# Deeper software pipeline for the attention branch probabilities: eight probability slots sharing memory with the transposed compressed probabilities, longer transpose and value lags, and compressed scaling moved to GpSimd

A Trainium2 kernel in raw Bass, reviewed for correctness before it was run.

## The reference

~~~python
import math
import jax, jax.numpy as jnp
from jax import lax
import numpy as np
D_MODEL = 1024
BATCH = 1
SEQ = 512
DEPTH = 2
N_A = DEPTH // 2
N_B = DEPTH - N_A
RET_HEADS = 4
RET_DK = D_MODEL // RET_HEADS
RET_DV = 2 * RET_DK
RET_CHUNK = 128
RET_ROT_BASE = 10000.0
NSA_HEADS = 16
NSA_GROUPS = 4
NSA_HD = D_MODEL // NSA_HEADS
NSA_REP = NSA_HEADS // NSA_GROUPS
L_CMP = 32
CMP_STRIDE = 16
L_SLC = 64
N_SELECT = 16
WINDOW = 512
CMP_HIDDEN = 4 * NSA_HD
Q_BLOCK = 128
ROPE_THETA = 500000.0
ROPE_DIMS = NSA_HD // 4
D_FF = -(-(8 * D_MODEL) // (3 * 256)) * 256
EPS = 1e-6
NEG = -1e30
BIG = 1e9
kernel_name = 'yoco_retnet_nsa_hybrid'
def rmsnorm(x, g):
    xf = x.astype(jnp.float32)
    y = xf * lax.rsqrt(jnp.mean(xf * xf, axis=-1, keepdims=True) + EPS)
    return (y * g.astype(jnp.float32)).astype(x.dtype)
def apply_rotary(x, freqs):
    n = freqs.shape[0]
    pos = jnp.arange(x.shape[1], dtype=jnp.float32)
    ang = pos[:, None] * freqs[None, :]
    cos = jnp.cos(ang)[None, :, None, :]
    sin = jnp.sin(ang)[None, :, None, :]
    xf = x.astype(jnp.float32)
    x1 = xf[..., :n]
    x2 = xf[..., n:2 * n]
    out = jnp.concatenate([x1 * cos - x2 * sin, x1 * sin + x2 * cos, xf[..., 2 * n:]], axis=-1)
    return out.astype(x.dtype)
def partial_rope_freqs():
    return ROPE_THETA ** (-jnp.arange(0, ROPE_DIMS, 2, dtype=jnp.float32) / ROPE_DIMS)
def swiglu(h, w_in, w_out):
    g, u = jnp.split(h @ w_in, 2, axis=-1)
    return (jax.nn.silu(g) * u) @ w_out
def retention(h, w_in, gn, w_out):
    B, T, _ = h.shape
    Hh, dk, dv, C = RET_HEADS, RET_DK, RET_DV, RET_CHUNK
    n = T // C
    q, k, v, g = jnp.split(h @ w_in, [Hh * dk, 2 * Hh * dk, 2 * Hh * dk + Hh * dv], axis=-1)
    freqs = 1.0 / (RET_ROT_BASE ** jnp.linspace(0.0, 1.0, dk // 2, dtype=jnp.float32))
    q = apply_rotary(q.reshape(B, T, Hh, dk), freqs).astype(jnp.float32)
    k = apply_rotary(k.reshape(B, T, Hh, dk), freqs).astype(jnp.float32) * (dk ** -0.5)
    v = v.reshape(B, T, Hh, dv).astype(jnp.float32)
    def chunks(a):
        return a.reshape(B, n, C, Hh, a.shape[-1]).transpose(1, 0, 3, 2, 4)
    qc, kc, vc = chunks(q), chunks(k), chunks(v)
    log_g = jnp.log1p(-jnp.exp2(-5.0 - jnp.arange(Hh, dtype=jnp.float32)))
    idx = jnp.arange(C, dtype=jnp.float32)
    diff = idx[:, None] - idx[None, :]
    decay = jnp.where(diff >= 0, jnp.exp(log_g[:, None, None] * jnp.maximum(diff, 0.0)), 0.0)
    scores = jnp.einsum('nbhid,nbhjd->nbhij', qc, kc) * decay
    inner = jnp.einsum('nbhij,nbhjv->nbhiv', scores, vc)
    q_decay = jnp.exp(log_g[:, None] * (idx + 1.0))[:, :, None]
    k_decay = jnp.exp(log_g[:, None] * (C - 1.0 - idx))[:, :, None]
    chunk_decay = jnp.exp(log_g * C)[:, None, None]
    def step(state, xs):
        qi, ki, vi = xs
        cross = jnp.einsum('bhid,bhdv->bhiv', qi, state) * q_decay
        state = state * chunk_decay + jnp.einsum('bhjd,bhjv->bhdv', ki * k_decay, vi)
        return state, cross
    _, cross = lax.scan(step, jnp.zeros((B, Hh, dk, dv), jnp.float32), (qc, kc, vc))
    o = (inner + cross).transpose(1, 0, 3, 2, 4).reshape(B, T, Hh, dv)
    mu = jnp.mean(o, axis=-1, keepdims=True)
    var = jnp.mean(jnp.square(o - mu), axis=-1, keepdims=True)
    o = ((o - mu) * lax.rsqrt(var + EPS)).reshape(B, T, Hh * dv) * gn.astype(jnp.float32)
    y = (jax.nn.silu(g.astype(jnp.float32)) * o).astype(h.dtype)
    return y @ w_out
def nsa_shared_kv(x, kv_norm, w_kv, cmp_pos_k, cmp_pos_v, cmp_w1_k, cmp_w2_k, cmp_w1_v, cmp_w2_v):
    B, T, _ = x.shape
    G, d = NSA_GROUPS, NSA_HD
    hk = rmsnorm(x, kv_norm)
    k_c, v_c, k_s, v_s, k_w, v_w = [a.reshape(B, T, G, d) for a in jnp.split(hk @ w_kv, 6, axis=-1)]
    freqs = partial_rope_freqs()
    k_c = apply_rotary(k_c, freqs)
    k_s = apply_rotary(k_s, freqs)
    k_w = apply_rotary(k_w, freqs)
    n_cmp = (T - L_CMP) // CMP_STRIDE + 1
    idx = np.arange(n_cmp)[:, None] * CMP_STRIDE + np.arange(L_CMP)[None, :]
    def compress(a, pos, w1, w2):
        blocks = a[:, idx] + pos[None, None, :, None, :]
        blocks = blocks.transpose(0, 1, 3, 2, 4).reshape(B, n_cmp, G, L_CMP * d)
        return jax.nn.gelu(blocks @ w1) @ w2
    ck = compress(k_c, cmp_pos_k, cmp_w1_k, cmp_w2_k)
    cv = compress(v_c, cmp_pos_v, cmp_w1_v, cmp_w2_v)
    pad = ((0, 0), (WINDOW, 0), (0, 0), (0, 0))
    return (ck, cv, k_s.transpose(0, 2, 1, 3), v_s.transpose(0, 2, 1, 3),
            jnp.pad(k_w, pad), jnp.pad(v_w, pad))
def nsa_attention(h, w_in, w_out, shared):
    ck, cv, ks_all, vs_all, kw_pad, vw_pad = shared
    B, T, _ = h.shape
    H, G, R, d = NSA_HEADS, NSA_GROUPS, NSA_REP, NSA_HD
    nb = T // Q_BLOCK
    n_cmp = ck.shape[1]
    n_slc = T // L_SLC
    n_sel = min(N_SELECT, n_slc)
    proj = h @ w_in
    q = apply_rotary(proj[..., :H * d].reshape(B, T, H, d), partial_rope_freqs()) * (d ** -0.5)
    gates = jax.nn.sigmoid(proj[..., H * d:].astype(jnp.float32))
    q = q.reshape(B, nb, Q_BLOCK, G, R, d).transpose(1, 0, 2, 3, 4, 5)
    gates = gates.reshape(B, nb, Q_BLOCK, G, R, 3).transpose(1, 0, 2, 3, 4, 5)
    cmp_end = jnp.arange(n_cmp) * CMP_STRIDE + L_CMP - 1
    cs = np.arange(n_cmp)[:, None] * CMP_STRIDE
    ss = np.arange(n_slc)[None, :] * L_SLC
    overlap = np.clip(np.minimum(cs + L_CMP, ss + L_SLC) - np.maximum(cs, ss), 0, None) / CMP_STRIDE
    overlap = jnp.asarray(overlap, dtype=jnp.float32)
    slc_ids = jnp.arange(n_slc)
    gather = jax.vmap(jax.vmap(lambda a, i: a[i]))
    def block(xs):
        bi, qb, gb = xs
        t = bi * Q_BLOCK + jnp.arange(Q_BLOCK)
        s = jnp.einsum('bqgrd,bngd->bgrqn', qb, ck, preferred_element_type=jnp.float32)
        valid = cmp_end[None, :] <= t[:, None]
        p_c = jax.nn.softmax(jnp.where(valid, s, NEG), axis=-1) * jnp.any(valid, axis=-1)[:, None]
        o_c = jnp.einsum('bgrqn,bngd->bqgrd', p_c.astype(cv.dtype), cv)
        imp = jnp.einsum('bgqn,ns->bgqs', jnp.sum(p_c, axis=2), overlap)
        cur = t // L_SLC
        forced = (slc_ids[None, :] == 0) | (slc_ids[None, :] == cur[:, None]) | (slc_ids[None, :] == cur[:, None] - 1)
        causal_blk = slc_ids[None, :] * L_SLC <= t[:, None]
        imp = jnp.where(forced, BIG, jnp.where(causal_blk, imp, NEG))
        _, sel = lax.top_k(imp, n_sel)
        tok = (sel[..., None] * L_SLC + jnp.arange(L_SLC)).reshape(B, G, Q_BLOCK, n_sel * L_SLC)
        ks = gather(ks_all, tok)
        vs = gather(vs_all, tok)
        s = jnp.einsum('bqgrd,bgqkd->bgrqk', qb, ks, preferred_element_type=jnp.float32)
        p_s = jax.nn.softmax(jnp.where(tok[:, :, None] <= t[None, None, None, :, None], s, NEG), axis=-1)
        o_s = jnp.einsum('bgrqk,bgqkd->bqgrd', p_s.astype(vs.dtype), vs)
        kw = lax.dynamic_slice_in_dim(kw_pad, bi * Q_BLOCK, WINDOW + Q_BLOCK, axis=1)
        vw = lax.dynamic_slice_in_dim(vw_pad, bi * Q_BLOCK, WINDOW + Q_BLOCK, axis=1)
        spos = bi * Q_BLOCK - WINDOW + jnp.arange(WINDOW + Q_BLOCK)
        dist = t[:, None] - spos[None, :]
        wmask = (dist >= 0) & (dist < WINDOW) & (spos[None, :] >= 0)
        s = jnp.einsum('bqgrd,bsgd->bgrqs', qb, kw, preferred_element_type=jnp.float32)
        p_w = jax.nn.softmax(jnp.where(wmask, s, NEG), axis=-1)
        o_w = jnp.einsum('bgrqs,bsgd->bqgrd', p_w.astype(vw.dtype), vw)
        o = gb[..., 0:1] * o_c + gb[..., 1:2] * o_s + gb[..., 2:3] * o_w
        return o.astype(h.dtype)
    o = lax.map(block, (jnp.arange(nb), q, gates))
    o = o.transpose(1, 0, 2, 3, 4, 5).reshape(B, T, H * d)
    return o @ w_out
def setup_inputs(seed: int = 0) -> dict:
    key = jax.random.key(seed)
    ks = jax.random.split(key, 20)
    f32 = jnp.float32
    ret_in = 2 * RET_HEADS * RET_DK + 2 * RET_HEADS * RET_DV
    nsa_in = NSA_HEADS * NSA_HD + 3 * NSA_HEADS
    def w(k, shape, fan_in):
        return jax.random.normal(k, shape, f32) * (fan_in ** -0.5)
    def gain(k, shape):
        return 1.0 + 0.05 * jax.random.normal(k, shape, f32)
    return {
        'x': jax.random.normal(ks[0], (BATCH, SEQ, D_MODEL), f32),
        'norms': gain(ks[1], (DEPTH, 4, D_MODEL)),
        'ret_w_in': w(ks[2], (N_A, D_MODEL, ret_in), D_MODEL),
        'ret_gn': gain(ks[3], (N_A, RET_HEADS * RET_DV)),
        'ret_w_out': w(ks[4], (N_A, RET_HEADS * RET_DV, D_MODEL), RET_HEADS * RET_DV),
        'nsa_w_in': w(ks[5], (N_B, D_MODEL, nsa_in), D_MODEL),
        'nsa_w_out': w(ks[6], (N_B, NSA_HEADS * NSA_HD, D_MODEL), NSA_HEADS * NSA_HD),
        'kv_norm': gain(ks[7], (D_MODEL,)),
        'w_kv': w(ks[8], (D_MODEL, 6 * NSA_GROUPS * NSA_HD), D_MODEL),
        'cmp_pos_k': 0.1 * jax.random.normal(ks[9], (L_CMP, NSA_HD), f32),
        'cmp_pos_v': 0.1 * jax.random.normal(ks[10], (L_CMP, NSA_HD), f32),
        'cmp_w1_k': w(ks[11], (L_CMP * NSA_HD, CMP_HIDDEN), L_CMP * NSA_HD),
        'cmp_w2_k': w(ks[12], (CMP_HIDDEN, NSA_HD), CMP_HIDDEN),
        'cmp_w1_v': w(ks[13], (L_CMP * NSA_HD, CMP_HIDDEN), L_CMP * NSA_HD),
        'cmp_w2_v': w(ks[14], (CMP_HIDDEN, NSA_HD), CMP_HIDDEN),
        'ffn_w_in': w(ks[15], (DEPTH, D_MODEL, 2 * D_FF), D_MODEL),
        'ffn_w_out': w(ks[16], (DEPTH, D_FF, D_MODEL), D_FF),
    }
def reference(x, norms, ret_w_in, ret_gn, ret_w_out, nsa_w_in, nsa_w_out, kv_norm, w_kv,
              cmp_pos_k, cmp_pos_v, cmp_w1_k, cmp_w2_k, cmp_w1_v, cmp_w2_v, ffn_w_in, ffn_w_out):
    shared = None
    for layer in range(DEPTH):
        h = rmsnorm(x, norms[layer, 0])
        if layer < N_A:
            m = retention(h, ret_w_in[layer], ret_gn[layer], ret_w_out[layer])
        else:
            m = nsa_attention(h, nsa_w_in[layer - N_A], nsa_w_out[layer - N_A], shared)
        x = x + rmsnorm(m, norms[layer, 1])
        f = swiglu(rmsnorm(x, norms[layer, 2]), ffn_w_in[layer], ffn_w_out[layer])
        x = x + rmsnorm(f, norms[layer, 3])
        if layer == N_A - 1:
            shared = nsa_shared_kv(x, kv_norm, w_kv, cmp_pos_k, cmp_pos_v,
                                   cmp_w1_k, cmp_w2_k, cmp_w1_v, cmp_w2_v)
    return x
_drawn_inputs = setup_inputs
def setup_inputs(seed=0):
    import zlib
    import numpy as np
    out = dict(_drawn_inputs(seed))
    spreads = {}
    factors = {'cmp_pos_k': 4.803}
    for name, (base, spread) in spreads.items():
        noise = np.random.default_rng([zlib.crc32(name.encode()), seed]).standard_normal(out[name].shape)
        drawn = base * np.exp(spread * noise) if base else spread * noise
        out[name] = __import__('jax').numpy.asarray(drawn.astype(out[name].dtype))
    for name, factor in factors.items():
        out[name] = (out[name] * factor).astype(out[name].dtype)
    return out
~~~

## The kernel before

This version passed the check below.

Parts that the change does not touch are left out, as marked.

~~~python
from contextlib import ExitStack
import numpy as np
import concourse.bass as bass
from concourse import mybir
F32 = mybir.dt.float32
F32R = mybir.dt.float32r
BF16 = mybir.dt.bfloat16
ALU = mybir.AluOpType
ACT = mybir.ActivationFunctionType
AX = mybir.AxisListType
P = 128
D = 1024
T = 512
TT = T // P
KD = D // P
W = 512
RH, DK, DV = 4, 256, 512
NH, NG, REP, HD = 16, 4, 4, 64
FF = 2816
FJ = FF // 256
KF = FF // P
NCMP = 31
CB = 32
LP = 16
ROT = 8
EPS = 1e-6
NEG = -1e30
RAW = 8
RING = 4
U_RET = 0
U_RO = U_RET + RH * 3 * KD
U_FI = [U_RO + 2 * 16, 0]
U_FO = [U_FI[0] + FJ * KD, 0]
U_KV = U_FO[0] + 2 * KF
U_Q0 = U_KV + 3 * KD
U_Q1 = U_Q0 + KD
U_CMP = U_Q1 + KD
U_NO = U_CMP + LP
U_FI[1] = U_NO + 2 * KD
U_FO[1] = U_FI[1] + FJ * KD
U_END = U_FO[1] + 2 * KF
SET_A, SET_B = 0, 4
# ... lines 43 to 77 left out
def yoco_kernel(nc, x, norms, ret_w_in, ret_w_out, nsa_w_in, nsa_w_out, w_kv,
                cmp_w1_k, cmp_w2_k, cmp_w1_v, cmp_w2_v, ffn_w_in, ffn_w_out, feature_columns,
                c_ret, c_decay, c_causal, c_small, out):
    with ExitStack() as ctx:
        def sb(name, shape, dt=F32, stack=ctx):
            return stack.enter_context(nc.sbuf_tensor(name, shape, dt))
        def sem(name):
            return ctx.enter_context(nc.semaphore(name))
# ... lines 86 to 109 left out
        at += 2 * TT * ROT
        cmask = small[:, at:at + TT * CB].rearrange("p (t n) -> p t n", t=TT)
        at += TT * CB
        some = small[:, at:at + TT]
        at += TT
# ... lines 115 to 133 left out
        with ExitStack() as s:
            kvT = sb("kvT", [P, 2, KD, T], F32R, s)
            hT_n = sb("hT_n", [P, 2, KD, T], F32R, s)
            kT2 = sb("kT2", [P, 2, NG, 2, T], F32R, s)
            v_all = sb("v_all", [P, 2, TT, NG * HD], F32, s)
            cv_bd = sb("cv_bd", [P, NG, REP, HD], F32, s)
            ck2 = sb("ck2", [P, 2, NG, CB], F32R, s)
            w2k = sb("w2k", [P, 2, 2, HD], F32, s)
            w2v = sb("w2v", [P, 2, HD], F32, s)
            gates = sb("gates", [P, TT, NH, 3], F32, s)
            with ExitStack() as s2:
                gate_T = sb("gate_T", [P, T], F32, s2)
            nmax = sb("nmax", [P, 128], F32, s)
            lsum = sb("lsum", [P, 128], F32, s)
            linv = sb("linv", [P, 128], F32, s)
            cst = sb("cst", [P, 4, TT, NH], F32, s)
            with ExitStack() as s2:
                cT = sb("cT", [P, 8, T], F32, s2)
            with ExitStack() as s2:
                qs = sb("qs", [P, TT, 8, 2, HD], F32R, s2)
            with ExitStack() as s2:
                prob = sb("prob", [P, 4, W], F32, s2)
                cprobT = sb("cprobT", [P, NG, T], F32, s2)
            sb("over_cT", [P, 8 * T], F32, s)
            rope_t = sb("rope_t", [P, 4, TT * 8 * ROT], F32, s)
            shifted_o = rope_t[:, 0:2, :].rearrange("p n (k q) -> p n k q", k=2)
            gwhi = sb("gwhi", [P, KD, 48], F32R, s)
            gwlo = sb("gwlo", [P, KD, 48], F32R, s)
        with ExitStack() as s:
            kd = sb("kd", [P, 2, TT, NG, 2, 2 * HD], F32R, s)
        with ExitStack() as s:
            qT2 = sb("qT2", [P, NH, T], F32R, s)
            with ExitStack() as s2:
                ckz = sb("ckz", [P, 2, NG, REP, P], F32R, s2)
            pT0 = sb("pT0", [P, 2, TT, 2, P], F32R, s)
            with ExitStack() as s2:
                cprob = sb("cprob", [P, TT, W], F32, s2)
            pT2 = sb("pT2", [P, 2, TT, 2, P], F32R, s)
            v_hl = sb("v_hl", [P, 2, TT, NG, 2 * HD], F32R, s)
            with ExitStack() as s2:
                bT = sb("bT", [P, 2, 2, LP, 124], F32R, s2)
            sb("over_kT2", [P, 2 * NG * 2 * T], F32, s)
            pT1 = sb("pT1", [P, 2, TT, 2, P], F32R, s)
            pT = [pT0, pT1, pT2]
# ... lines 178 to 181 left out
        hid_k = work[:, 1, 0:248].rearrange("p (h n) -> p h n", h=2)
        hid_rep = work[:, 2:4, :].rearrange("p h (g r n) -> p h g r n", g=NG, r=REP)
        v_tok0 = work[:, 0:4, :]
        k_tok = work[:, 4:8, :].rearrange("p (c a) (b n) -> p c (a b) n", c=2, b=2)
# ... lines 186 to 188 left out
        ps = ctx.enter_context(nc.psum_tensor("ps", [P, 8, W], F32))
        names = """consts_in tables_in gain_in nsa_in w_hi w_lo w_used
            norm_sq norm_std norm_rstd normed hT_psum hT_hi hT_lo
            tile_out post_sq post_base post_std post_rstd post_gain x_ready masks casts
            rot_prod rot_sum qk_hi qk_lo v_hi v_lo s_full s_dec s_hi s_lo
            g_silu o_full o_copied o_bn o_mv o_var o_std o_rstd o_cent y_done yT_psum yT_hi yT_lo
            ff_silu ff_a ff_hi ff_lo
            kv_v kv_k rope_prod rope_done kd_hi kd_lo gw_hi gw_lo gate_full gate_done
            tp_full tp_act tp_dve shifted b_hi b_lo q_copied qs_hi qs_lo
            gate_sig gate_T_full hid_done hid_T_full hid_k_done rep_zero rep_done ckz_zero ckz_done cT_full cT_act cT_dve ck_full ck_hi ck_lo cv_full cv_done
            v_hl_hi v_hl_lo
            cs_full cs_masked cs_max cs_sub cs_exp cs_sum cs_inv cs_coef cs_scaled cs_tp cs_pT oc_full oc_done
            sc_full max_done exp_done l_inv p_scaled pt_full pt_hi pt_lo pv_done o_shifted o_part o_done
            oT_hi oT_lo stored""".split()
        S = {n: sem(n) for n in names}
        x_in = [sem(f"x_in{t}") for t in range(TT)]
        raw_in = [sem(f"raw_in{i}") for i in range(RAW)]
        block = ctx.enter_context(nc.Block())
        T_LAG, V_LAG = 3, 5
        C_STEP = 3
        def where(n):
            ig, u = divmod(n, 8)
            return *block_of(ig), (u // 2) % 2, 2 * (u // 4) + u % 2
        def block_of(ig):
            return (3, 0, 2, 1)[ig % TT], ig // TT
        def block_end(n, late):
            ig, rest = divmod(n - V_LAG - 1 - late, 8)
            return ig - 1 if rest == 0 and ig >= 1 else None
        def splits_after(j, k):
            if j > 0:
                return k + 1 if k + 1 < KD else None
            return {0: 0, 4: 1, 5: 2, 6: 3}.get(k)
        def plus(c, it, per):
            return c if it is None else c + it * per
        @block.sync
        def _(sp):
            def load(u, src, it=None, per=0, cols=1):
                if u >= RAW or it is not None:
                    sp.wait_ge(S["w_lo"], plus(u - RAW + 1, it, per))
                dst = raw[:, u % RAW, :]
                if cols > 1:
                    dst = dst.rearrange("p (c n) -> p c n", c=cols)
# ... lines 231 to 276 left out
            sp.wait_ge(S["stored"], 64)
        @block.gpsimd
        def _(pool):
            def gain_load(i):
                layer, n = i // 2, 1 + 2 * (i % 2)
                pool.dma_start(gain_row[:], norms[layer, n:n + 1, :].broadcast_to([P, D])).then_inc(S["gain_in"], 16)
            pool.wait_ge(x_in[TT - 1], 16)
            pool.dma_start(rot_tab[:].rearrange("p a b -> p (a b)"), c_ret).then_inc(S["tables_in"], 16)
# ... lines 285 to 287 left out
            pool.wait_ge(S["consts_in"], 32)
            nc.gpsimd.tensor_copy(ident_b[:], ident).then_inc(S["y_done"], 1)
            with pool.Fori(0, RH) as h:
                for t in range(TT):
                    pool.wait_ge(S["o_copied"], h * 4 + (t + 1))
                    pool.wait_ge(S["o_rstd"], h + 1)
                    pool.nop(nofuse=True)
                    nc.gpsimd.tensor_scalar(work[:, 4 + t, :], work[:, 4 + t, :], mv[:, t, 0:1], gvar[:, 2, t:t + 1],
                                            ALU.subtract, ALU.mult).then_inc(S["o_cent"], 1)
                for t in range(TT):
                    pool.wait_ge(S["g_silu"], h * 4 + (t + 1))
                    pool.wait_ge(S["o_cent"], h * 4 + (t + 2))
                    nc.gpsimd.tensor_tensor(y[:, t, bass.ds(h * DV, DV)], work[:, 4 + t, :], gate_r[:, t, :],
                                            ALU.mult).then_inc(S["y_done"], 1)
            pool.wait_ge(S["x_ready"], 4)
            gain_load(1)
# ... lines 304 to 307 left out
            pool.dma_start(w2v[:, :, :], cmp_w2_v.rearrange("(h p) d -> p h d", p=P)).then_inc(S["nsa_in"], 16)
            pool.dma_start(gw[:], nsa_w_in[0].rearrange("(k p) n -> p k n", p=P)[:, :, NH * HD:NH * HD + 48]
                           ).then_inc(S["nsa_in"], 16)
            pool.wait_ge(S["tp_act"], 4)
# ... lines 312 to 315 left out
            pool.wait_ge(S["gate_full"], 1)
            nc.gpsimd.memset(ckz[:].bitcast(F32), 0.0).then_inc(S["ckz_zero"], 1)
            pool.wait_ge(S["qs_lo"], 4)
            nc.gpsimd.memset(hid_rep[:], 0.0).then_inc(S["rep_zero"], 1)
            for b in range(2):
                pool.wait_ge(S["v_hl_hi"], b + 1)
                nc.gpsimd.tensor_tensor(v_hl[:, b, :, :, HD:].rearrange("p t g d -> p (t g) d"),
                                        v_all[:, b].rearrange("p t (g d) -> p (t g) d", d=HD),
                                        v_hl[:, b, :, :, 0:HD].bitcast(F32).rearrange("p t g d -> p (t g) d"),
                                        ALU.subtract).then_inc(S["v_hl_lo"], 1)
            pool.wait_ge(S["ckz_zero"], 1)
            pool.wait_ge(S["ck_lo"], 1)
            for part in range(2):
                for r in range(REP):
                    nc.gpsimd.tensor_copy(ckz[:, part, :, r, r * CB:r * CB + NCMP],
                                          ck2[:, part, :, 0:NCMP].bitcast(F32)).then_inc(S["ckz_done"], 1)
            for i in range(TT):
                sc = cprob[:, i, :].rearrange("p (h n) -> p h n", h=NH)
                pool.wait_ge(S["cs_max"], i + 1)
                nc.gpsimd.tensor_tensor(sc, sc, cst[:, 0, i, :].unsqueeze(2).broadcast_to([P, NH, CB]), ALU.subtract
                                        ).then_inc(S["cs_sub"], 1)
            for n in range(128 + V_LAG + 4):
                ig = block_end(n, 2)
                if ig is not None:
                    i, g = block_of(ig)
                    o = o_T[:, 2 * g:2 * g + 2, i * P:(i + 1) * P]
                    pool.wait_ge(S["o_shifted"], 2 * (ig + 1))
                    pool.wait_ge(S["oc_done"], KD)
                    nc.gpsimd.tensor_tensor(o, o, shifted_o[:, ig % 2], ALU.add).then_inc(S["o_part"], 1)
                if n < 128:
                    i, g, b, r = where(n)
                    w = (i + 1) * P
                    h = g * REP + r
                    pool.wait_ge(S["l_inv"], n + 1)
                    nc.gpsimd.tensor_scalar(prob[:, n % 4, 0:w], prob[:, n % 4, 0:w], linv[:, n:n + 1],
                                            gates[:, i, h, 1 + b:2 + b], ALU.mult, ALU.mult
                                            ).then_inc(S["p_scaled"], 1)
            pool.wait_ge(S["x_ready"], 12)
            gain_load(3)
        @block.scalar
        def _(act):
            A = nc.scalar.activation
            def hi(u, it=None, per=0):
                act.wait_ge(raw_in[u % RAW], plus(16 * (u // RAW + 1), it, 16 * (per // RAW)))
                if u >= RING:
                    act.wait_ge(S["w_used"], plus(u - 3, it, per))
                A(whi[:, u % RING, :], raw[:, u % RAW, :], ACT.Copy).then_inc(S["w_hi"], 1)
            def x_squares(j, t):
                A(normed_v[:, t, :], xs[:, t, :], ACT.Square, scale=D ** -0.5, accum_out=means[:, j, t:t + 1]
                  ).then_inc(S["norm_sq"], 1)
                act.wait_ge(S["norm_sq"], 4 * j + t + 1)
                A(std[:, j, t:t + 1], means[:, j, t:t + 1], ACT.Sqrt, bias=eps[:, 0:1]).then_inc(S["norm_std"], 1)
            def hT_hi(j, dests, u):
                if j == 0:
                    act.wait_ge(S["consts_in"], 32)
                else:
                    hi(u)
                for k in range(KD):
# ... lines 374 to 383 left out
            def out_phase(i, u0, tiles, before=None):
# ... lines 385 to 393 left out
                for t in range(TT + 1):
                    if t < TT:
                        if t < TT - 1:
                            act.wait_ge(S["tile_out"], 3 * i + t + 1)
                        else:
                            act.wait_ge(S["w_used"], u0 + 2 * tiles)
                        half_square(i, 1, t)
                        act.wait_ge(S["post_sq"], 8 * i + 5 + t)
                        A(std[:, 4 + i, t:t + 1], halves[:, i, 1, t:t + 1], ACT.Sqrt, bias=base[:, i, t:t + 1]
                          ).then_inc(S["post_std"], 1)
                    if t >= 1 and i < 3:
# ... lines 405 to 414 left out
            with act.Fori(0, 2) as it:
                for p in range(2):
                    u0 = 24 * p
                    xb, yb = (SET_A, SET_B) if p == 0 else (SET_B, SET_A)
                    def n4(c):
                        return it * 8 + (4 * p + c)
# ... lines 421 to 536 left out
            for n in range(16):
# ... lines 538 to 540 left out
                for m in range(2 * n, 2 * n + 2):
                    kv_i, lp = divmod(m, LP)
                    A(bT[:, 0, kv_i, lp, :].rearrange("p (g n) -> p g n", g=NG),
                      cT[:, kv_i * 4:kv_i * 4 + 4, 2 * lp:2 * lp + 481:16], ACT.Identity,
                      bias=pos_sb[:, kv_i, lp:lp + 1]).then_inc(S["b_hi"], 1)
                if n < 8:
                    c, t = divmod(n, TT)
                    act.wait_ge(S["rope_done"], 2 * (c + 2))
                    A(kd[:, c, t, :, 0, :].rearrange("p g (u d) -> p g u d", u=2),
                      k_tok[:, c, t, :].rearrange("p (g d) -> p g d", g=NG).unsqueeze(2)
                      .broadcast_to([P, NG, 2, HD]), ACT.Copy).then_inc(S["kd_hi"], 1)
            q_copies(1, SET_A)
            act.wait_ge(S["gate_full"], 1)
# ... lines 554 to 574 left out
            act.wait_ge(S["ck_full"], 1)
            A(ck2[:, 0, :, 0:NCMP], ps[:, SET_B + 1, 0:124].rearrange("p (g n) -> p g n", g=NG), ACT.Copy
              ).then_inc(S["ck_hi"], 1)
            tp_items(24, 32)
# ... lines 579 to 585 left out
            for i in range(TT):
                act.wait_ge(S["cs_sub"], i + 1)
                A(cprob[:, i, :], cprob[:, i, :], ACT.Exp).then_inc(S["cs_exp"], 1)
            def oT_hi(k):
                act.wait_ge(S["o_done"], 2 * TT * (k // 2 + 1))
                A(oT[:, 0, k, :], o_T[:, k, :], ACT.Copy).then_inc(S["oT_hi"], 1)
            for n in range(128 + V_LAG + 2):
                c = n - C_STEP - 1
                if 0 <= c < TT:
                    act.wait_ge(S["cs_tp"], c + 1)
                    A(cprobT[:, :, c * P:(c + 1) * P], ps[:, 7, :].rearrange("p (g q) -> p g q", g=NG), ACT.Copy
                      ).then_inc(S["cs_pT"], 1)
                elif TT <= c < TT + KD:
                    act.wait_ge(S["oc_full"], c - TT + 1)
                    A(o_T[:, c - TT, :], ps[:, 7, :], ACT.Copy).then_inc(S["oc_done"], 1)
                m = n - T_LAG
                if 0 <= m < 128:
                    i = where(m)[0]
                    act.wait_ge(S["pt_full"], m + 1)
                    if m == 4:
                        act.wait_ge(S["cs_tp"], TT)
                    if m >= 6:
                        act.wait_ge(S["pv_done"], m // 2 - 2)
                    A(pT[m // 2 % 3][:, 0, 0:i + 1, m % 2, :],
                      ps[:, 4 + m % 2, 0:(i + 1) * P].rearrange("p (j q) -> p j q", q=P), ACT.Copy
                      ).then_inc(S["pt_hi"], 1)
                if n < 128:
                    w = (where(n)[0] + 1) * P
                    act.wait_ge(S["max_done"], n + 1)
                    if n >= 4:
                        act.wait_ge(S["pt_full"], n - 3)
                    A(prob[:, n % 4, 0:w], ps[:, n % 4, 0:w], ACT.Exp, bias=nmax[:, n:n + 1],
                      accum_out=lsum[:, n:n + 1]).then_inc(S["exp_done"], 1)
                if n == 128 + T_LAG:
                    for k in range(4):
                        oT_hi(k)
                ig = block_end(n, 0)
                if ig is not None:
                    o = ps[:, 6 + ig % 2, :].rearrange("p (k r q) -> p k r q", k=2, r=2)
                    act.wait_ge(S["pv_done"], 4 * (ig + 1))
                    if ig >= 2:
                        act.wait_ge(S["o_part"], ig - 1)
                    A(shifted_o[0:HD, ig % 2], o[HD:P, :, 0, :], ACT.Copy).then_inc(S["o_shifted"], 1)
                    A(shifted_o[HD:P, ig % 2], o[0:HD, :, 1, :], ACT.Copy).then_inc(S["o_shifted"], 1)
            nc.scalar.preload_act_table(ACT.Sqrt)
            out_phase(2, U_NO, KD, oT_hi)
            ffn(1)
        @block.vector
        def _(dve):
            V = nc.vector
# ... lines 636 to 639 left out
            def normalise(j, t):
                dve.wait_ge(S["norm_std"], 4 * j + t + 1)
                V.reciprocal(rstd[:, j, t:t + 1], std[:, j, t:t + 1]).then_inc(S["norm_rstd"], 1)
                dve.wait_ge(S["norm_rstd"], 4 * j + t + 1)
                V.tensor_scalar(normed_v[:, t, :], xs[:, t, :], rstd[:, j, t:t + 1], None, ALU.mult
                                ).then_inc(S["normed"], 1)
            def hT_lo(j, dests, u):
                if j > 0:
                    lo(u)
                for k in range(KD):
                    dve.wait_ge(S["hT_hi"], 8 * j + k + 1)
                    for dst, gain in dests:
                        ins = V.scalar_tensor_tensor(
                            out=dst[:, 1, k, :], in0=ps[:, SET_B + k % 4, :], scalar=gains[:, gain, k:k + 1],
                            in1=dst[:, 0, k, :].bitcast(F32), op0=ALU.mult, op1=ALU.subtract)
                    ins.then_inc(S["hT_lo"], 1)
                    if splits_after(j, k) is not None:
                        lo(u + splits_after(j, k))
            def gained(i, half, t):
                V.tensor_tensor(normed_v[:, t, half * W:(half + 1) * W], ps[:, (SET_B, SET_A)[half] + t, :],
                                gain_row[:, half * W:(half + 1) * W], ALU.mult).then_inc(S["post_gain"], 1)
            def out_phase(i, u0, tiles, before=None):
                for n in range(4, 2 * tiles):
# ... lines 663 to 672 left out
                for t in range(TT + 1):
                    if t < TT:
# ... lines 675 to 680 left out
                        V.scalar_tensor_tensor(out=xs[:, t, :], in0=normed_v[:, t, :],
                                               scalar=rstd[:, 4 + i, t:t + 1], in1=xs[:, t, :],
                                               op0=ALU.mult, op1=ALU.add).then_inc(S["x_ready"], 1)
                    if t >= 1 and i < 3:
                        normalise(i + 1, t - 1)
# ... lines 686 to 755 left out
            def yT_lo(k):
                dve.wait_ge(S["yT_hi"], k + 1)
                V.scalar_tensor_tensor(out=yT[:, 1, k, :], in0=ps[:, SET_A + k % 4, :],
                                       scalar=ret_gain[:, k:k + 1], in1=yT[:, 0, k, :].bitcast(F32),
                                       op0=ALU.mult, op1=ALU.subtract).then_inc(S["yT_lo"], 1)
            for k in range(4):
                yT_lo(k)
            out_phase(0, U_RO, 16, yT_lo)
            def ffn(layer):
# ... lines 765 to 767 left out
                def job(b, par, it=None):
# ... lines 769 to 772 left out
                    for f in range(2):
                        dve.wait_ge(S["ff_silu"], plus(2 * (f0 + b) + f + 1, it, 4))
                        V.tensor_tensor(work[:, 4 + 2 * q + f, :], ps[:, bank + 2 + f, :], work[:, 2 * q + f, :],
                                        ALU.mult).then_inc(S["ff_a"], 1)
                    for f in range(2):
                        dve.wait_ge(S["ff_hi"], plus(2 * (f0 + b) + f + 1, it, 4))
# ... lines 779 to 793 left out
            def rope(buf, heads, r):
# ... lines 795 to 800 left out
                for n, (src, f) in enumerate(((a, cos), (b, sin), (a, sin), (b, cos))):
                    V.tensor_tensor(t[n], src, f, ALU.mult).then_inc(S["rope_prod"], 1)
                dve.wait_ge(S["rope_prod"], 4 * (r + 1))
                V.tensor_tensor(a, t[0], t[1], ALU.subtract).then_inc(S["rope_done"], 1)
# ... lines 805 to 841 left out
            for n in range(16):
                lo(U_Q0 + 4 + n)
                for m in range(2 * n, 2 * n + 2):
                    kv_i, lp = divmod(m, LP)
                    dve.wait_ge(S["b_hi"], m + 1)
                    V.scalar_tensor_tensor(
                        out=bT[:, 1, kv_i, lp, :].rearrange("p (g n) -> p g n", g=NG),
                        in0=cT[:, kv_i * 4:kv_i * 4 + 4, 2 * lp:2 * lp + 481:16],
                        scalar=pos_sb[:, kv_i, lp:lp + 1],
                        in1=bT[:, 0, kv_i, lp, :].bitcast(F32).rearrange("p (g n) -> p g n", g=NG),
                        op0=ALU.add, op1=ALU.subtract).then_inc(S["b_lo"], 1)
                if n < 8:
                    c, t = divmod(n, TT)
                    dve.wait_ge(S["kd_hi"], n + 1)
                    V.tensor_tensor(kd[:, c, t, :, 1, :].rearrange("p g (u d) -> p g u d", u=2),
                                    k_tok[:, c, t, :].rearrange("p (g d) -> p g d", g=NG).unsqueeze(2)
                                    .broadcast_to([P, NG, 2, HD]),
                                    kd[:, c, t, :, 0, :].bitcast(F32).rearrange("p g (u d) -> p g u d", u=2),
                                    ALU.subtract).then_inc(S["kd_lo"], 1)
# ... lines 861 to 875 left out
            for ht in range(2):
                V.tensor_copy(hid_rep[:, ht, :, :, 0:NCMP],
                              ps[:, SET_B, 248 + 124 * ht:372 + 124 * ht]
                              .rearrange("p (g n) -> p g n", g=NG).unsqueeze(2)
                              .broadcast_to([P, NG, REP, NCMP])).then_inc(S["rep_done"], 1)
            dve.wait_ge(S["ck_hi"], 1)
            V.tensor_tensor(ck2[:, 1, :, 0:NCMP], ps[:, SET_B + 1, 0:124].rearrange("p (g n) -> p g n", g=NG),
                            ck2[:, 0, :, 0:NCMP].bitcast(F32), ALU.subtract).then_inc(S["ck_lo"], 1)
            tp_items(24, 32)
            qs_lo(1)
            dve.wait_ge(S["cv_full"], 1)
            for g in range(NG):
                V.tensor_tensor(cv_bd[:, g], ps[:, SET_B + 2, g * HD:(g + 1) * HD].unsqueeze(1)
                                .broadcast_to([P, REP, HD]),
                                diag4.unsqueeze(2).broadcast_to([P, REP, HD]), ALU.mult
                                ).then_inc(S["cv_done"], 1)
            for g in (0, 2):
                dve.wait_ge(S["cT_full"], g + 1)
                V.tensor_copy(cs_T[:, g, :], ps[:, SET_B + g, :]).then_inc(S["cT_dve"], 1)
                if g == 0:
                    tp_items(32, 40)
            for i in range(TT):
                sc = cprob[:, i, :].rearrange("p (h n) -> p h n", h=NH)
                dve.wait_ge(S["cs_full"], i + 1)
                V.tensor_tensor(sc, ps[:, SET_A + i, :].rearrange("p (h n) -> p h n", h=NH),
                                cmask[:, i].unsqueeze(1).broadcast_to([P, NH, CB]), ALU.add
                                ).then_inc(S["cs_masked"], 1)
                dve.wait_ge(S["cs_masked"], i + 1)
                V.tensor_reduce(cst[:, 0, i, :], sc, AX.X, ALU.max).then_inc(S["cs_max"], 1)
            def scale_compressed(i):
                sc = cprob[:, i, :].rearrange("p (h n) -> p h n", h=NH)
                dve.wait_ge(S["cs_exp"], i + 1)
                V.tensor_reduce(cst[:, 1, i, :], sc, AX.X, ALU.add).then_inc(S["cs_sum"], 1)
                dve.wait_ge(S["cs_sum"], i + 1)
                V.reciprocal(cst[:, 2, i, :], cst[:, 1, i, :]).then_inc(S["cs_inv"], 1)
                dve.wait_ge(S["cs_inv"], i + 1)
                V.scalar_tensor_tensor(out=cst[:, 3, i, :], in0=cst[:, 2, i, :], scalar=some[:, i:i + 1],
                                       in1=gates[:, i, :, 0], op0=ALU.mult, op1=ALU.mult
                                       ).then_inc(S["cs_coef"], 1)
                dve.wait_ge(S["cs_coef"], i + 1)
                V.tensor_tensor(sc, sc, cst[:, 3, i, :].unsqueeze(2).broadcast_to([P, NH, CB]), ALU.mult
                                ).then_inc(S["cs_scaled"], 1)
            def oT_lo(k):
                dve.wait_ge(S["oT_hi"], k + 1)
                V.tensor_tensor(oT[:, 1, k, :], o_T[:, k, :], oT[:, 0, k, :].bitcast(F32),
                                ALU.subtract).then_inc(S["oT_lo"], 1)
            for n in range(128 + V_LAG + 5):
                if n < 128:
                    w = (where(n)[0] + 1) * P
                    dve.wait_ge(S["sc_full"], n + 1)
                    V.tensor_reduce(nmax[:, n:n + 1], ps[:, n % 4, 0:w], AX.X, ALU.max, negate=True
                                    ).then_inc(S["max_done"], 1)
                if 1 <= n <= 128:
                    dve.wait_ge(S["exp_done"], n)
                    V.reciprocal(linv[:, n - 1:n], lsum[:, n - 1:n]).then_inc(S["l_inv"], 1)
                m = n - T_LAG
                if 0 <= m < 128:
                    i = where(m)[0]
                    p_hi, p_lo = (pT[m // 2 % 3][:, part, 0:i + 1, m % 2, :] for part in range(2))
                    dve.wait_ge(S["pt_hi"], m + 1)
                    V.tensor_tensor(p_lo, ps[:, 4 + m % 2, 0:(i + 1) * P].rearrange("p (j q) -> p j q", q=P),
                                    p_hi.bitcast(F32), ALU.subtract).then_inc(S["pt_lo"], 1)
                if 1 <= n <= TT:
                    scale_compressed(n - 1)
                if n == 128 + T_LAG:
                    for k in range(4):
                        oT_lo(k)
                ig = block_end(n, 3)
                if ig is not None:
                    i, g = block_of(ig)
                    dve.wait_ge(S["o_part"], ig + 1)
                    for par in range(2):
                        q = slice(par * HD, (par + 1) * HD)
                        o = o_T[q, 2 * g:2 * g + 2, i * P:(i + 1) * P]
                        V.tensor_tensor(o, ps[q, 6 + ig % 2, :].rearrange("p (k r q) -> p k r q", k=2, r=2)[:, :, par, :],
                                        o, ALU.add).then_inc(S["o_done"], 1)
            out_phase(2, U_NO, KD, oT_lo)
            ffn(1)
        @block.tensor
        def _(pe):
            M = nc.tensor.matmul
            def unit(u, it=None, per=0):
                pe.wait_ge(S["w_lo"], plus(u + 1, it, per))
            def rows(bank, h, k, u, t, start, stop):
# ... lines 960 to 962 left out
                M(ps[:, bank + t, :], a_hi, wlo[:, r, :], start=False, stop=False)
                return M(ps[:, bank + t, :], a_lo, whi[:, r, :], start=False, stop=stop)
            def by_token(bank, h, k, u, start, stop, parts=None):
                r = u % RING
                if parts is not None:
# ... lines 968 to 976 left out
                    last.then_inc(S["w_used"], 1)
                    return
                for t in range(TT):
                    last = rows(bank, h, k, u, t, start, stop)
                last.then_inc(S["w_used"], 1)
            def by_feature(bank, h, k, u, start, stop, parts=None):
                r = u % RING
                if parts is not None:
# ... lines 985 to 993 left out
                    last.then_inc(S["w_used"], 1)
                    return
                for f in range(4):
                    c = slice(f * P, (f + 1) * P)
# ... lines 998 to 1114 left out
            def items(lo_m, hi_m):
                for m in range(lo_m, hi_m):
                    if m >= 4 and m not in (8, 9, 10, 11):
                        pe.wait_ge(S["tp_act" if m % 2 else "tp_dve"], (m - 4) // 2 + 1)
                    for t in range(TT):
                        if m < 8:
# ... lines 1121 to 1185 left out
            pe.wait_ge(S["rep_done"], 2)
            for g in range(NG):
                for ht in range(2):
                    last = M(ps[:, SET_B + 2, g * HD:(g + 1) * HD], hid_rep[:, ht, g].rearrange("p r n -> p (r n)"),
# ... lines 1190 to 1212 left out
            for i in range(TT):
                for g in range(NG):
                    last = nc.tensor.transpose(ps[:, SET_A + i, g * P:(g + 1) * P], cs_T[:, g, i * P:(i + 1) * P],
                                               ident)
                last.then_inc(S["cs_full"], 1)
            def compressed(c):
                if c < TT:
                    pe.wait_ge(S["cs_scaled"], c + 1)
                    if c == 0:
                        pe.wait_ge(S["cT_act"], 2)
                    else:
                        pe.wait_ge(S["cs_pT"], c)
                    for g in range(NG):
                        last = nc.tensor.transpose(ps[:, 7, g * P:(g + 1) * P], cprob[:, c, g * P:(g + 1) * P],
                                                   ident)
                    last.then_inc(S["cs_tp"], 1)
                else:
                    k = c - TT
                    g, pair = divmod(k, 2)
                    if k == 0:
                        pe.wait_ge(S["cs_pT"], TT)
                    else:
                        pe.wait_ge(S["oc_done"], k)
                    M(ps[:, 7, :], cv_bd[:, g, 2 * pair:2 * pair + 2, :].rearrange("p r d -> p (r d)"),
                      cprobT[:, g, :], start=True, stop=True).then_inc(S["oc_full"], 1)
            def scores(n):
                i, g, b, r = where(n)
                w = (i + 1) * P
                if n >= 4:
                    pe.wait_ge(S["exp_done"], n - 3)
                else:
                    pe.wait_ge(S["cs_masked"], n + 1)
                q = qT2[:, g * REP + r, i * P:(i + 1) * P]
                M(ps[:, n % 4, 0:w], q, kT2[:, b, g, 0, 0:w], start=True, stop=False)
                M(ps[:, n % 4, 0:w], q, kT2[:, b, g, 1, 0:w], start=False, stop=False)
                M(ps[:, n % 4, w - P:w], ident_b[:], causal_b[:], start=False, stop=True).then_inc(S["sc_full"], 1)
            def turn_probs(n):
                pe.wait_ge(S["p_scaled"], n + 1)
                if n >= 2:
                    pe.wait_ge(S["pt_lo"], n - 1)
                for j in range(where(n)[0] + 1):
                    last = nc.tensor.transpose(ps[:, 4 + n % 2, j * P:(j + 1) * P], prob[:, n % 4, j * P:(j + 1) * P],
                                               ident)
                last.then_inc(S["pt_full"], 1)
            def values(m):
                i, g, b, r = where(2 * m)
                ig = m // 4
                pe.wait_ge(S["pt_lo"], 2 * m + 2)
                if m == 0:
                    pe.wait_ge(S["v_hl_lo"], 2)
                if m % 4 == 0:
                    if ig == 1:
                        pe.wait_ge(S["oc_done"], KD)
                    if ig >= 2:
                        pe.wait_ge(S["o_done"], 2 * (ig - 1))
                for j in range(i + 1):
                    for part in range(2):
                        last = M(ps[:, 6 + ig % 2, r * P:(r + 2) * P], v_hl[:, b, j, g, :],
                                 pT[m % 3][:, part, j].rearrange("p r q -> p (r q)"),
                                 start=(b == 0 and j == 0 and part == 0),
                                 stop=(b == 1 and j == i and part == 1))
                last.then_inc(S["pv_done"], 1)
            for n in range(128 + V_LAG):
                if n < 128:
                    scores(n)
                if T_LAG <= n < 128 + T_LAG:
                    turn_probs(n - T_LAG)
                if C_STEP <= n < C_STEP + TT + KD:
                    compressed(n - C_STEP)
                if n > V_LAG and (n - V_LAG) % 2 == 1:
                    values((n - V_LAG) // 2)
            pe.wait_ge(S["o_done"], 2 * TT * NG)
            out_proj(oT, U_NO, KD, "oT", 0)
            ffn(1)
_INS = ['x', 'norms', 'ret_w_in', 'ret_w_out', 'nsa_w_in', 'nsa_w_out', 'w_kv', 'cmp_w1_k', 'cmp_w2_k', 'cmp_w1_v', 'cmp_w2_v', 'ffn_w_in', 'ffn_w_out']
_OUTS = [((1, T, D), 'float32')]
def kernel(**inputs):
# ... lines 1290 to 1299 left out
    for name, a in feeds:
        arrays[f"in_{name}_dram"] = a
        args.append(nc.dram_tensor(f"in_{name}_dram", a.shape, _mybir.dt.from_np(a.dtype), kind="ExternalInput").ap())
    for i, (shape, dtype) in enumerate(_OUTS):
        dt = _mybir.dt.from_np(_np.dtype(dtype))
        args.append(nc.dram_tensor(f"out_{i}_dram", shape, dt, kind="ExternalOutput").ap())
    yoco_kernel(nc, *args)
    r = _run(nc, [arrays], core_ids=[0])
    got = tuple(r.results[0][f"out_{i}_dram"] for i in range(len(_OUTS)))
    return got[0]
~~~

## The change

The selected and window branches get more slack between exponent, scaling, transpose and value product by raising `T_LAG`, `V_LAG` and `C_STEP` by two and giving `prob` eight slots instead of four. No SBUF is added: slots 4 to 7 are the memory of `cprobT`, so `place(n)` keeps to four slots for the first sixteen items and moves to eight once the compressed branch is finished. The broadcast multiply that scales the compressed probabilities moves from the Vector engine to GpSimd, which takes load off the Vector engine in the first iterations.

~~~diff
--- before.py
+++ after.py
@@ -151,10 +151,10 @@
                 cT = sb("cT", [P, 8, T], F32, s2)
             with ExitStack() as s2:
                 qs = sb("qs", [P, TT, 8, 2, HD], F32R, s2)
             with ExitStack() as s2:
-                prob = sb("prob", [P, 4, W], F32, s2)
-                cprobT = sb("cprobT", [P, NG, T], F32, s2)
+                prob = sb("prob", [P, 8, W], F32, s2)
+                cprobT = prob[:, 4:8, :]
             sb("over_cT", [P, 8 * T], F32, s)
             rope_t = sb("rope_t", [P, 4, TT * 8 * ROT], F32, s)
             shifted_o = rope_t[:, 0:2, :].rearrange("p n (k q) -> p n k q", k=2)
             gwhi = sb("gwhi", [P, KD, 48], F32R, s)
@@ -203,13 +203,15 @@
         S = {n: sem(n) for n in names}
         x_in = [sem(f"x_in{t}") for t in range(TT)]
         raw_in = [sem(f"raw_in{i}") for i in range(RAW)]
         block = ctx.enter_context(nc.Block())
-        T_LAG, V_LAG = 3, 5
-        C_STEP = 3
+        T_LAG, V_LAG = 5, 7
+        C_STEP = 5
         def where(n):
             ig, u = divmod(n, 8)
             return *block_of(ig), (u // 2) % 2, 2 * (u // 4) + u % 2
+        def place(n):
+            return n % 4 if n < 16 else n % 8
         def block_of(ig):
             return (3, 0, 2, 1)[ig % TT], ig // TT
         def block_end(n, late):
             ig, rest = divmod(n - V_LAG - 1 - late, 8)
@@ -334,8 +336,13 @@
                 pool.wait_ge(S["cs_max"], i + 1)
                 nc.gpsimd.tensor_tensor(sc, sc, cst[:, 0, i, :].unsqueeze(2).broadcast_to([P, NH, CB]), ALU.subtract
                                         ).then_inc(S["cs_sub"], 1)
             for n in range(128 + V_LAG + 4):
+                if 1 <= n <= TT:
+                    sc = cprob[:, n - 1, :].rearrange("p (h n) -> p h n", h=NH)
+                    pool.wait_ge(S["cs_coef"], n)
+                    nc.gpsimd.tensor_tensor(sc, sc, cst[:, 3, n - 1, :].unsqueeze(2).broadcast_to([P, NH, CB]),
+                                            ALU.mult).then_inc(S["cs_scaled"], 1)
                 ig = block_end(n, 2)
                 if ig is not None:
                     i, g = block_of(ig)
                     o = o_T[:, 2 * g:2 * g + 2, i * P:(i + 1) * P]
@@ -346,9 +353,9 @@
                     i, g, b, r = where(n)
                     w = (i + 1) * P
                     h = g * REP + r
                     pool.wait_ge(S["l_inv"], n + 1)
-                    nc.gpsimd.tensor_scalar(prob[:, n % 4, 0:w], prob[:, n % 4, 0:w], linv[:, n:n + 1],
+                    nc.gpsimd.tensor_scalar(prob[:, place(n), 0:w], prob[:, place(n), 0:w], linv[:, n:n + 1],
                                             gates[:, i, h, 1 + b:2 + b], ALU.mult, ALU.mult
                                             ).then_inc(S["p_scaled"], 1)
             pool.wait_ge(S["x_ready"], 12)
             gain_load(3)
@@ -611,11 +618,13 @@
                       ).then_inc(S["pt_hi"], 1)
                 if n < 128:
                     w = (where(n)[0] + 1) * P
                     act.wait_ge(S["max_done"], n + 1)
-                    if n >= 4:
-                        act.wait_ge(S["pt_full"], n - 3)
-                    A(prob[:, n % 4, 0:w], ps[:, n % 4, 0:w], ACT.Exp, bias=nmax[:, n:n + 1],
+                    if 20 <= n < 24:
+                        act.wait_ge(S["oc_full"], KD)
+                    elif n >= 4:
+                        act.wait_ge(S["pt_full"], n - 3 if n < 20 else n - 7)
+                    A(prob[:, place(n), 0:w], ps[:, n % 4, 0:w], ACT.Exp, bias=nmax[:, n:n + 1],
                       accum_out=lsum[:, n:n + 1]).then_inc(S["exp_done"], 1)
                 if n == 128 + T_LAG:
                     for k in range(4):
                         oT_hi(k)
@@ -901,9 +910,9 @@
                                 cmask[:, i].unsqueeze(1).broadcast_to([P, NH, CB]), ALU.add
                                 ).then_inc(S["cs_masked"], 1)
                 dve.wait_ge(S["cs_masked"], i + 1)
                 V.tensor_reduce(cst[:, 0, i, :], sc, AX.X, ALU.max).then_inc(S["cs_max"], 1)
-            def scale_compressed(i):
+            def compressed_factor(i):
                 sc = cprob[:, i, :].rearrange("p (h n) -> p h n", h=NH)
                 dve.wait_ge(S["cs_exp"], i + 1)
                 V.tensor_reduce(cst[:, 1, i, :], sc, AX.X, ALU.add).then_inc(S["cs_sum"], 1)
                 dve.wait_ge(S["cs_sum"], i + 1)
@@ -911,11 +920,8 @@
                 dve.wait_ge(S["cs_inv"], i + 1)
                 V.scalar_tensor_tensor(out=cst[:, 3, i, :], in0=cst[:, 2, i, :], scalar=some[:, i:i + 1],
                                        in1=gates[:, i, :, 0], op0=ALU.mult, op1=ALU.mult
                                        ).then_inc(S["cs_coef"], 1)
-                dve.wait_ge(S["cs_coef"], i + 1)
-                V.tensor_tensor(sc, sc, cst[:, 3, i, :].unsqueeze(2).broadcast_to([P, NH, CB]), ALU.mult
-                                ).then_inc(S["cs_scaled"], 1)
             def oT_lo(k):
                 dve.wait_ge(S["oT_hi"], k + 1)
                 V.tensor_tensor(oT[:, 1, k, :], o_T[:, k, :], oT[:, 0, k, :].bitcast(F32),
                                 ALU.subtract).then_inc(S["oT_lo"], 1)
@@ -935,9 +941,9 @@
                     dve.wait_ge(S["pt_hi"], m + 1)
                     V.tensor_tensor(p_lo, ps[:, 4 + m % 2, 0:(i + 1) * P].rearrange("p (j q) -> p j q", q=P),
                                     p_hi.bitcast(F32), ALU.subtract).then_inc(S["pt_lo"], 1)
                 if 1 <= n <= TT:
-                    scale_compressed(n - 1)
+                    compressed_factor(n - 1)
                 if n == 128 + T_LAG:
                     for k in range(4):
                         oT_lo(k)
                 ig = block_end(n, 3)
@@ -1250,9 +1256,9 @@
                 pe.wait_ge(S["p_scaled"], n + 1)
                 if n >= 2:
                     pe.wait_ge(S["pt_lo"], n - 1)
                 for j in range(where(n)[0] + 1):
-                    last = nc.tensor.transpose(ps[:, 4 + n % 2, j * P:(j + 1) * P], prob[:, n % 4, j * P:(j + 1) * P],
+                    last = nc.tensor.transpose(ps[:, 4 + n % 2, j * P:(j + 1) * P], prob[:, place(n), j * P:(j + 1) * P],
                                                ident)
                 last.then_inc(S["pt_full"], 1)
             def values(m):
                 i, g, b, r = where(2 * m)
~~~

## The check

The check is the build for the chip, then a run in the instruction-level simulator with its race detector on. The run must end, and the outputs must be finite and agree with the reference within bounds. The ways it can end:

A. it passes
B. a data race: two accesses to the same memory (SBUF, PSUM or DRAM) that nothing orders, a PSUM bank conflict among them
C. a semaphore race: a wait that different increments can meet, or an increment or clear that is not ordered with a wait and can change what the wait sees
D. deadlock or hang: instructions wait on each other for ever, whether the build finds the cycle, the simulator stops, or the run times out
E. NaN or inf turns up in an output or on the way
F. wrong values: finite, but they differ from the reference by more than the check allows
G. a read of memory that was never written or still holds another tile's data, or an access out of bounds
H. the build refuses the kernel: no space, an operand or instruction that the hardware rules do not allow, or a check of the builder such as low-precision accumulation
I. the chip stops the program with an error

## The review, before the run

**Slot reuse in `prob`.** Items 0 to 15 use `n % 4`, later ones `n % 8`.
- Items 16 to 19 follow 12 to 15 in slots 0 to 3. The wait `n - 3` gives `pt_full` >= 13 to 16, which is the previous occupant.
- Items 20 to 23 enter slots 4 to 7, the memory of `cprobT`. `act.wait_ge(S["oc_full"], KD)` means all eight matmuls that read `cprobT` are done.
- From 24 on the previous occupant is n-8, and `n - 7` covers it.

No overwrite is possible here.

**Size and layout.** `[P, 8, W]` equals the two old tensors together. `prob[:, 4:8, :]` is `[P, 4, 512]`, the old `cprobT` shape, at the old offset.

**Compressed scaling on GpSimd.** `pool.wait_ge(S["cs_coef"], n)` follows the Vector engine's sum, reciprocal and factor, and those follow `cs_exp`. The in-place write of `cprob` is therefore ordered after the ACT write and the Vector read. PE waits for `cs_scaled`. ACT writes `pT2`, which lies over `cprob`, only after `cs_tp` reaches 4. All operands are in SBUF.

**Loop ends.**
- PE reaches n = 134, which is `values(63)`.
- `block_end` for ig = 15 falls at 136 on ACT, 138 on GpSimd and 139 on Vector, each the last trip of its loop.
- `n == 128 + T_LAG` is 133, inside both loops that use it.

**PSUM banks.** Score banks are guarded by `exp_done` >= n-3. Banks 4 and 5 are guarded by `pt_lo`. Bank 7 passes from the compressed outputs to the value groups under `oc_done`. No conflict found.

**Cross-engine order, the place that deserves least trust.** The engines run separate in-order streams, so a wait blocks everything behind it on its engine. While only four slots are in use, `exp(n)` waits for `pt_full` >= n-3, the transpose of item n-4. With the old `T_LAG` of 3 that transpose was in PE trip n-1. With 5 it is in PE trip n+1. For n = 4 to 19, PE must therefore finish all of trip n while ACT still stands at `exp(n)`.

The PE waits in trip n, tested against that:
- `scores(n)` needs `exp_done` n-3: safe.
- `turn_probs(n-5)` needs `p_scaled` n-4 and `pt_lo` n-6: safe.
- `compressed(n-5)` needs `cs_pT` or `oc_done` from the ACT copy c = n-6, which stands at the start of ACT trip n, before `exp(n)`: just safe.
- `values` needs `pt_lo` n-6: safe.
- `values(4)` has one more wait, `if ig == 1: pe.wait_ge(S["oc_done"], KD)`.

`values(4)` runs in PE trip 2·4 + 8 = 16. The eighth `oc_done` comes from c = 11, and `c = n - C_STEP - 1` puts it in ACT trip 17.

To reach trip 17, ACT must pass `exp(16)`. Since 16 < 20, that waits for `pt_full` >= 13. The thirteenth increment is `turn_probs(12)`, in PE trip 17.

The state is then:
- PE in trip 16 has issued `scores(16)`, `turn_probs(11)` and `compressed(11)`. `pt_full` is 12 and `oc_full` is 8. It waits for `oc_done` 8.
- ACT in trip 16 has copied c = 10, so `oc_done` is 7. It has done `pt_hi` for item 11 and waits for `pt_full` 13.

Neither can move, and no other engine increments either semaphore. Vector then stops for `exp_done` 17, and GpSimd stops behind it.

In the old version `values(4)` was in PE trip 14 and the eighth copy in ACT trip 15. `exp(14)` waited for `pt_full` 11, which is `turn_probs(10)` in PE trip 13, so there was no cycle. Raising all three lags by two leaves the `n - 3` wait where it was, and that closes the cycle.

No race or bad read was found in the trips before the stop, and numerics are unchanged.

Chances: A 3%, B 2%, C 1%, D 92%, E 0%, F 1%, G 0%, H 1%, I 0%.

Forecast: D

## The result

The version deadlocked.

~~~text
DeadlockException: Deadlock detected!
simulate(): machine quiescent with 34 timeline(s) still parked — deadlock:
  core 0 I-1001: parked on DeviceAcquire { device: Engine { engine: Pool, component: WAIT_STAGE }, role: OTHER, parts: DeviceParts { mask: 65535, mode: 0 } }
  core 0 I-1003: parked on DeviceAcquire { device: Engine { engine: Pool, component: WAIT_STAGE }, role: OTHER, parts: DeviceParts { mask: 65535, mode: 0 } }
  core 0 I-10448: parked on DeviceAcquire { device: Engine { engine: PE, component: WAIT_STAGE }, role: OTHER, parts: DeviceParts { mask: 65535, mode: 0 } }
  core 0 I-10448: parked on SemWait { wait: SyncWait { sync_type: semaphore, id: 200, ant_name: Some("oc_done"), wait_mode: sem_ge_imm, wait_value: Some(8), wait_reg: None }, receive_overhead_ns: 29 }
  core 0 I-10449: parked on DeviceAcquire { device: Engine { engine: PE, component: WAIT_STAGE }, role: OTHER, parts: DeviceParts { mask: 65535, mode: 0 } }
  core 0 I-10451: parked on DeviceAcquire { device: Engine { engine: PE, component: WAIT_STAGE }, role: OTHER, parts: DeviceParts { mask: 65535, mode: 0 } }
  core 0 I-10452: parked on DeviceAcquire { device: Engine { engine: PE, component: WAIT_STAGE }, role: OTHER, parts: DeviceParts { mask: 65535, mode: 0 } }
  core 0 I-10453: parked on DeviceAcquire { device: Engine { engine: PE, component: WAIT_STAGE }, role: OTHER, parts: DeviceParts { mask: 65535, mode: 0 } }
  core 0 I-10455: parked on DeviceAcquire { device: Engine { engine: PE, component: WAIT_STAGE }, role: OTHER, parts: DeviceParts { mask: 65535, mode: 0 } }
  core 0 I-2732: parked on DeviceAcquire { device: Engine { engine: Activation, component: WAIT_STAGE }, role: OTHER, parts: DeviceParts { mask: 65535, mode: 0 } }
  core 0 I-2732: parked on SemWait { wait: SyncWait { sync_type: semaphore, id: 206, ant_name: Some("pt_full"), wait_mode: sem_ge_imm, wait_value: Some(13), wait_reg: None }, receive_overhead_ns: 8 }
  core 0 I-2734: parked on DeviceAcquire { device: Engine { engine: Activation, component: WAIT_STAGE }, role: OTHER, parts: DeviceParts { mask: 65535, mode: 0 } }
  core 0 I-2735: parked on DeviceAcquire { device: Engine { engine: Activation, component: WAIT_STAGE }, role: OTHER, parts: DeviceParts { mask: 65535, mode: 0 } }
  core 0 I-2737: parked on DeviceAcquire { device: Engine { engine: Activation, component: WAIT_STAGE }, role: OTHER, parts: DeviceParts { mask: 65535, mode: 0 } }
  core 0 I-2739: parked on DeviceAcquire { device: Engine { engine: Activation, component: WAIT_STAGE }, role: OTHER, parts: DeviceParts { mask: 65535, mode: 0 } }
[cut]
~~~

## The repair

A later version passed the same check. Against the failing version:

~~~diff
--- before.py
+++ after.py
@@ -199,19 +199,19 @@
             v_hl_hi v_hl_lo
             cs_full cs_masked cs_max cs_sub cs_exp cs_sum cs_inv cs_coef cs_scaled cs_tp cs_pT oc_full oc_done
             sc_full max_done exp_done l_inv p_scaled pt_full pt_hi pt_lo pv_done o_shifted o_part o_done
             oT_hi oT_lo stored""".split()
         S = {n: sem(n) for n in names}
         x_in = [sem(f"x_in{t}") for t in range(TT)]
         raw_in = [sem(f"raw_in{i}") for i in range(RAW)]
         block = ctx.enter_context(nc.Block())
         T_LAG, V_LAG = 5, 7
-        C_STEP = 5
+        C_STEP = 4
         def where(n):
             ig, u = divmod(n, 8)
             return *block_of(ig), (u // 2) % 2, 2 * (u // 4) + u % 2
         def place(n):
             return n % 4 if n < 16 else n % 8
         def block_of(ig):
             return (3, 0, 2, 1)[ig % TT], ig // TT
         def block_end(n, late):
             ig, rest = divmod(n - V_LAG - 1 - late, 8)
~~~

## Why

The fault is in how three shifted lags meet a wait that stayed where it was. `T_LAG, V_LAG = 5, 7` and `C_STEP = 5` all move later. While only four probability slots are in use, the exponent still waits for `n - 3 if n < 20`, the transpose of the item four before it.

PE code order around the stop:
- Trip 16 runs `scores(16)`, `turn_probs(11)`, `compressed(11)` and `values(4)`.
- Trip 17 begins with `scores(17)` and then `turn_probs(12)`.

`values(4)` falls in trip 16 because (16 − 7) is odd and 9 // 2 = 4. It is the first product with `ig == 1`, so it has the extra wait `pe.wait_ge(S["oc_done"], KD)`, which asks for 8.

ACT code order:
- Trip 16 begins with the copy for c = 10 (`c = n - C_STEP - 1`), then the high part of item 11, then the exponent of item 16.
- Trip 17 begins with the copy for c = 11, whose `oc_done` increment is the eighth.

The copies with c from 4 to 11 give the eight increments, so after c = 10 the count is 7. The exponent of item 16 asks `pt_full` for 16 − 3 = 13, and the thirteenth increment belongs to `turn_probs(12)`.

PE therefore stands in trip 16 at `oc_done` 8, which lies behind ACT's exponent 16. ACT stands in trip 16 at `pt_full` 13, which lies behind PE's `values(4)`. No other engine increments either semaphore.

The only semaphore waits in the printed part of the message are these two: PE on `oc_done` with value 8, ACT on `pt_full` with value 13. Among the PE lines shown, only `values(4)` asks `oc_done` for 8, since `compressed` asks for at most 7. On ACT the high part of item 12 also asks `pt_full` for 13. It comes in trip 17, after the exponent, so the exponent is the parked one.

The repair changes one line, `C_STEP = 4`. PE and ACT both use the constant:
- `compressed(11)` moves to PE trip 15, and the copy c = 11 moves to the start of ACT trip 16, before exponent 16.
- To reach that copy ACT needs exponent 15, which waits for `pt_full` 12.
- That is `turn_probs(11)`, issued in PE trip 16 before `values(4)`.

So `oc_done` reaches 8, `values(4)` runs, and trip 17 supplies `pt_full` 13. `compressed(11)` itself needs `oc_done` 7 from ACT trip 15. That needs exponent 14 and `pt_full` 11, which is `turn_probs(10)`, earlier in the same PE trip 15.

This cures the cycle and does not merely hide it: every wait keeps its meaning, and the needed increment moves in front of the wait that blocked it. The repaired version passed the same check.

The repair leaves alone `place(n)`, `cprobT = prob[:, 4:8, :]`, the `oc_full` wait for items 20 to 23, and the scaling moved to GpSimd. None of them is at fault, although the four-slot phase is why the tight `n - 3` wait remains until item 20.

The evidence does not settle whether other lag combinations work. The part of the message after the cut is not known, and nothing shows what the deeper pipeline gains in time.

## On a chip

Yes: the cycle lies in the program's own waits and each engine's order, not in timing or a checker rule, so a chip would hang in the same place (not run). The Trainium skill page "Debugging Trainium Hangs" names an unsatisfiable set of semaphore waits as a cause of kernel hangs, and says that such an execute ends in `NRT_TIMEOUT` or status 1204.

## The review in hindsight

The forecast was right, and the review named both waits with the values the tool later printed. The deciding step was to convert each wait into the trip of the instruction that increments it: `oc_done` 8 to ACT trip 17, `pt_full` 13 to PE trip 17, with both waiters in trip 16. Checking the old lags the same way showed why the earlier version ran.

One detail is wrong. The review says "Vector then stops for `exp_done` 17". In its trip 17 the Vector engine first meets `dve.wait_ge(S["sc_full"], n + 1)`, which asks for 18. PE, stopped in trip 16, has issued only `scores(16)`, so `sc_full` is 17 and Vector stops there. The `exp_done` wait comes later in the same trip. The cycle between PE and ACT is unaffected.

## What to carry to other kernels

When the lags of a software pipeline change, write down for every wait the trip of the waiter and the trip of the instruction that makes the last needed increment, on each engine's in-order stream. Moving several lags by the same amount need not preserve the order if one wait, such as a slot-reuse wait, keeps its old distance. Look especially at waits that occur once, such as the hand-over of a bank between phases: here no cycle was found among the repeated waits alone, and a single hand-over closed one.
